# A change to a kernel

A Trainium2 kernel in Tile. Each change is traced through the code before it is run; then its result is given, and at the end why.

## The inputs

From the reference program:

~~~python
D_MODEL = 1024
BATCH = 1
SEQ = 512
DEPTH = 2
DEC_BATCH = 1
DEC_SEQ = 512
PAST_LEN = 128
ATT_HEADS = 8
ATT_KV_HEADS = 2
ATT_GROUP = ATT_HEADS // ATT_KV_HEADS
ATT_HEAD_DIM = 64
WINDOW = 128
ATT_BLOCK = 128
ROPE_THETA = 500000.0
ROPE_DIM = ATT_HEAD_DIM // 4
HG_HEADS = 8
HG_KEY_DIM = 64
HG_VAL_DIM = 64
HG_CHUNK = 64
D_FF = 4 * D_MODEL
ALPHA = (2 * DEPTH) ** 0.25
BETA = (8 * DEPTH) ** -0.25
LN_EPS = 1e-5
RMS_EPS = 1e-6
ATT_Q = ATT_HEADS * ATT_HEAD_DIM
ATT_KV = ATT_KV_HEADS * ATT_HEAD_DIM
HG_K = HG_HEADS * HG_KEY_DIM
HG_V = HG_HEADS * HG_VAL_DIM
SPLIT_SIZES = (ATT_Q, ATT_KV, ATT_KV, HG_K, HG_K, HG_K, HG_V, HG_V, D_MODEL, D_MODEL)
D_IN = sum(SPLIT_SIZES)
kernel_name = 'hybrid_gated_swa_hgrn2_encoder'
_drawn_inputs = setup_inputs
def setup_inputs(seed: int = 0) -> dict:
    key = jax.random.key(seed)
    ks = jax.random.split(key, 16)
    n = jax.random.normal
    f32 = jnp.float32
    return {
        'x_prompt': n(ks[0], (BATCH, SEQ, D_MODEL), f32),
        'x_sample': n(ks[1], (DEC_BATCH, DEC_SEQ, D_MODEL), f32),
        'w_in': n(ks[2], (DEPTH, D_MODEL, D_IN), f32) * D_MODEL ** -0.5,
        'att_sink': n(ks[3], (DEPTH, ATT_HEADS), f32) * 0.5,
        'hgrn_lb': n(ks[4], (DEPTH, 2, HG_K), f32) * 0.5,
        'hgrn_norm_g': 1.0 + 0.02 * n(ks[5], (DEPTH, HG_VAL_DIM), f32),
        'w_proj_att': n(ks[6], (DEPTH, ATT_Q, D_MODEL), f32) * ATT_Q ** -0.5,
        'w_proj_hgrn': n(ks[7], (DEPTH, HG_V, D_MODEL), f32) * HG_V ** -0.5,
        'w_out': n(ks[8], (DEPTH, D_MODEL, D_MODEL), f32) * (D_MODEL ** -0.5 * BETA),
        'ln1_g': 1.0 + 0.02 * n(ks[9], (DEPTH, D_MODEL), f32),
        'ln1_b': 0.02 * n(ks[10], (DEPTH, D_MODEL), f32),
        'w_ff1': n(ks[11], (DEPTH, D_MODEL, D_FF), f32) * D_MODEL ** -0.5,
        'w_ff2': n(ks[12], (DEPTH, D_FF, D_MODEL), f32) * (D_FF ** -0.5 * BETA),
        'ln2_g': 1.0 + 0.02 * n(ks[13], (DEPTH, D_MODEL), f32),
        'ln2_b': 0.02 * n(ks[14], (DEPTH, D_MODEL), f32),
    }
def setup_inputs(seed=0):
    import zlib
    import numpy as np
    out = dict(_drawn_inputs(seed))
    spreads = {}
    factors = {'att_sink': 8.0, 'hgrn_lb': 6.963, 'hgrn_norm_g': 8.0}
    for name, (base, spread) in spreads.items():
        noise = np.random.default_rng([zlib.crc32(name.encode()), seed]).standard_normal(out[name].shape)
        drawn = base * np.exp(spread * noise) if base else spread * noise
        out[name] = __import__('jax').numpy.asarray(drawn.astype(out[name].dtype))
    for name, factor in factors.items():
        out[name] = (out[name] * factor).astype(out[name].dtype)
    return out
~~~

## The kernel

This version passes the check below.

~~~python
from contextlib import ExitStack
import numpy as np
import concourse.bass as bass
import concourse.tile as tile
from concourse import mybir
from concourse._compat import with_exitstack
F32 = mybir.dt.float32
F32R = mybir.dt.float32r
U8 = mybir.dt.uint8
AF = mybir.ActivationFunctionType
ALU = mybir.AluOpType
AX = mybir.AxisListType
PSUM = bass.MemoryType.PSUM
DEPTH = 2
D = 1024
SEQ = 512
NG = 2
P = 128
KT = D // P
DFF = 4 * D
ALPHA = (2 * DEPTH) ** 0.25
LN_EPS = 1e-5
RMS_EPS = 1e-6
NEG = -1.0e30
ROPE_THETA = 500000.0
ROPE_DIM = 16
C_AQ, C_AK, C_AV = 0, 512, 640
C_HQ, C_FF, C_FB, C_HI, C_HG = 768, 1280, 1792, 2304, 2816
C_GA, C_GB = 3328, 4352
K_COS, K_SIN, K_MASK, K_ID, K_ONE, K_END = 0, 512, 1024, 1408, 1536, 1664
LEVELS = (1, 2, 4, 8, 16, 32, 64)
SHORT = LEVELS[:5]
CHUNKS = ((0, 1, 2), (3, 2, 1))
M_END = (1 + len(SHORT)) * 32
def shape_constants():
    half = ROPE_DIM // 2
    inv = np.power(
        np.float32(ROPE_THETA),
        -np.arange(0, ROPE_DIM, 2, dtype=np.float32) / np.float32(ROPE_DIM),
    ).astype(np.float32)
    ang = np.arange(SEQ, dtype=np.float32)[None, :] * inv[:, None]
    c = np.zeros((P, K_END), np.float32)
    m = np.zeros((P, M_END), np.float32)
    c[:, K_COS:K_COS + SEQ] = 1.0
    for r in range(P):
        d = r % 64
        if d < ROPE_DIM:
            c[r, K_COS:K_COS + SEQ] = np.cos(ang[d % half])
            c[r, K_SIN:K_SIN + SEQ] = np.sin(ang[d % half]) * (-1.0 if d < half else 1.0)
    q = np.arange(P)[:, None]
    j = np.arange(P)[None, :]
    c[:, K_MASK:K_MASK + P] = np.where(j >= q, 0.0, NEG)
    c[:, K_MASK + 2 * P:K_MASK + 3 * P] = np.where(j <= q, 0.0, NEG)
    c[:, K_ID:K_ID + P] = np.eye(P, dtype=np.float32)
    c[:, K_ONE:K_ONE + P] = np.where(q // 64 == j // 64, 1.0 / 64.0, 0.0)
    s = np.arange(P)[:, None]
    r = s % 32
    i = np.arange(32)[None, :]
    m[:, :32] = r == i
    for n, h in enumerate(SHORT):
        m[:, (n + 1) * 32:(n + 2) * 32] = (r // (2 * h) == i // (2 * h)) & (r // h != i // h)
    return c, m
@with_exitstack
def tile_encoder_trunk(
    ctx: ExitStack,
    tc: tile.TileContext,
    x_prompt, x_sample, w_in, att_sink, hgrn_lb, hgrn_norm_g, w_proj_att, w_proj_hgrn,
    w_out, ln1_g, ln1_b, w_ff1, w_ff2, ln2_g, ln2_b, cst, msk,
    y_prompt, y_sample,
):
    nc = tc.nc
    glob = ctx.enter_context(tc.tile_pool(name="glob", bufs=1))
    psum = ctx.enter_context(tc.tile_pool(name="psum", bufs=4, space=PSUM))
    dram = ctx.enter_context(tc.tile_pool(name="dram", bufs=1, space=bass.MemoryType.DRAM))
    xin = [x_prompt[0], x_sample[0]]
    yout = [y_prompt[0], y_sample[0]]
    x_res = dram.tile([NG * SEQ, D], F32, name="x_res")
    o_sp = [dram.tile([8, P, NG * SEQ], F32, name=f"o_sp{l}") for l in range(DEPTH)]
    gates = [dram.tile([2, KT, P, NG * SEQ], F32, name=f"gates{l}") for l in range(DEPTH)]
    def mm_ps():
        return psum.tile([P, 512], F32, tag="mm", name="mm")
    def sm_ps():
        return psum.tile([P, 512], F32, tag="sm", name="sm")
    def raw_tile():
        return glob.tile([P, 1024], F32, tag="raw", name="raw", bufs=3)
    def w_tile():
        return glob.tile([P, 2, 1024], F32R, tag="w", name="w", bufs=3)
    def slots(pool):
        return lambda: pool.tile([P, 2048], F32R, tag="X", name="X", bufs=8)
    ident = glob.tile([P, P], F32, name="ident")
    nc.scalar.dma_start(ident, cst[:, K_ID:K_ID + P])
    def split(hi, lo, src, eng=None, first=None):
        (first or nc.scalar.copy)(hi, src)
        (eng or nc.gpsimd).tensor_tensor(lo, src, hi.bitcast(F32), op=ALU.subtract)
    def pool_copy(dst, src):
        nc.gpsimd.tensor_scalar(dst, src, 1.0, None, op0=ALU.mult)
    def load_w(srcs, first=None, second=None):
        raw = raw_tile()
        rv = raw.rearrange("p (k n) -> p k n", n=P)
        k = 0
        for s in srcs:
            n = s.shape[0] // P
            nc.sync.dma_start(rv[:, k:k + n, :], s.rearrange("(k p) n -> p k n", p=P))
            k += n
        w = w_tile()
        split(w[:, 0, :k * P], w[:, 1, :k * P], raw[:, :k * P], second, first)
        return w.rearrange("p a (k n) -> p a k n", n=P)
    def mm3(ps, steps):
        n = len(steps)
        for i, (ah, al, bh, bl) in enumerate(steps):
            nc.tensor.matmul(ps, ah, bh, start=(i == 0), stop=False)
            nc.tensor.matmul(ps, ah, bl, start=False, stop=False)
            nc.tensor.matmul(ps, al, bh, start=False, stop=(i == n - 1))
    class Fm:
        def __init__(self, alloc):
            self.t = {
                (g, q, a): alloc().rearrange("p (k t) -> p k t", t=SEQ)
                for g in range(NG) for q in range(2) for a in range(2)
            }
        def at(self, g, k, a):
            return self.t[g, k // 4, a][:, k % 4, :]
        def put(self, j, nat):
            g, t0 = divmod(j * P, SEQ)
            for q in range(2):
                ps = sm_ps()
                for k in range(4):
                    nc.tensor.transpose(
                        ps[:, k * P:(k + 1) * P], nat[:, (4 * q + k) * P:(4 * q + k + 1) * P], ident
                    )
                pv = ps.rearrange("p (k t) -> p k t", t=P)
                hi = self.t[g, q, 0][:, :, t0:t0 + P]
                nc.scalar.copy(hi, pv)
                nc.vector.tensor_tensor(
                    self.t[g, q, 1][:, :, t0:t0 + P], pv, hi.bitcast(F32), op=ALU.subtract
                )
    def project(w, x, g, ks=range(KT)):
        ps = mm_ps()
        mm3(ps, [(w[:, 0, i], w[:, 1, i], x.at(g, k, 0), x.at(g, k, 1)) for i, k in enumerate(ks)])
        return ps
    def layer_norm(y, gb, st):
        s6 = st.tile([P, 2, nc.vector.BN_STATS_DIM], F32, tag="s6", name="s6", bufs=2)
        for n in range(2):
            nc.vector.bn_stats(s6[:, n], y[:, n * 512:(n + 1) * 512])
        mv = st.tile([P, nc.vector.BN_AGGR_DIM], F32, tag="mv", name="mv", bufs=2)
        nc.vector.bn_aggr(mv, s6)
        rs = st.tile([P, 1], F32, tag="rs", name="rs", bufs=2)
        nc.scalar.activation(out=rs, in_=mv[:, 1:2], func=AF.Sqrt, bias=LN_EPS)
        nc.vector.reciprocal(rs, rs)
        nb = st.tile([P, 1], F32, tag="nb", name="nb", bufs=2)
        nc.vector.tensor_scalar(nb, mv[:, 0:1], rs, -1.0, op0=ALU.mult, op1=ALU.mult)
        a, b = y[:, :512], y[:, 512:]
        nc.scalar.activation(out=b, in_=b, func=AF.Identity, bias=nb, scale=rs)
        nc.vector.scalar_tensor_tensor(a, a, mv[:, 0:1], gb[0][0], op0=ALU.subtract, op1=ALU.mult)
        nc.vector.tensor_tensor(b, b, gb[0][1], op=ALU.mult)
        nc.vector.scalar_tensor_tensor(a, a, rs, gb[1][0], op0=ALU.mult, op1=ALU.add)
        nc.gpsimd.tensor_tensor(b, b, gb[1][1], op=ALU.add)
    def gate_maker(l, x, pool):
        todo = [(w, m) for w in range(2) for m in range(KT)]
        def gate(n=1):
            for _ in range(n):
                if not todo:
                    return
                which, m = todo.pop(0)
                c0 = (C_GA, C_GB)[which] + m * P
                w = load_w([w_in[l][:, c0:c0 + P]])
                for g in range(NG):
                    gt = pool.tile([P, SEQ], F32, tag="gt", name="gt", bufs=2)
                    nc.scalar.activation(out=gt, in_=project(w, x, g), func=AF.Sigmoid)
                    nc.sync.dma_start(gates[l][which, m][:, g * SEQ:(g + 1) * SEQ], gt)
                    yield
        return gate
    def hgrn(l, x, gate):
        with tc.tile_pool(name=f"hg{l}", bufs=1) as hp:
            mk = hp.tile([P, M_END], U8, name="mk")
            mk_raw = raw_tile()
            nc.sync.dma_start(mk_raw[:, :M_END], msk)
            nc.vector.tensor_copy(mk, mk_raw[:, :M_END])
            ones = hp.tile([P, P], F32R, name="ones")
            nc.sync.dma_start(mk_raw[:, P * 2:P * 3], cst[:, K_ONE:K_ONE + P])
            nc.vector.tensor_copy(ones, mk_raw[:, P * 2:P * 3])
            bd = [hp.tile([P, 2, SEQ], F32, name=f"bd{g}") for g in range(NG)]
            near = [hp.tile([P, 4, 2, 32], F32, name=f"near{g}") for g in range(NG)]
            at = [hp.tile([P, 4, 2, P], F32, name=f"at{g}") for g in range(NG)]
            st = [hp.tile([P, 2, 3, P], F32, name=f"st{g}") for g in range(NG)]
            for t in bd + near + at + st:
                nc.gpsimd.memset(t, 0.0)
            def t2k(dt=F32):
                return hp.tile([P, SEQ], dt, tag="t2k", name="t2k", bufs=5)
            def prep(p, u):
                for col in (C_FF, C_FB, C_HQ, C_HI, C_HG):
                    if l == 0 and p == 0 and col == C_FF:
                        w = w_first
                    else:
                        w = load_w(
                            [w_in[l][:, col + p * P:col + (p + 1) * P]],
                            *((nc.vector.tensor_copy, nc.vector) if l == 0 and p == 0 and col in (C_FB,) else ()),
                        )
                    for g in range(NG):
                        ps = project(w, x, g)
                        r = u[g]
                        if col in (C_FF, C_FB):
                            d = int(col == C_FB)
                            if not d:
                                r["f"] = hp.tile([P, 2, SEQ], F32, tag="F", name="F", bufs=3)
                                r["k"] = hp.tile([P, 2, SEQ], F32, tag="K", name="K", bufs=4)
                            f = r["f"][:, 1 - d]
                            nc.scalar.activation(out=f, in_=ps, func=AF.Sigmoid)
                            if l:
                                nc.gpsimd.tensor_scalar(
                                    f, f, oml[:, d, p:p + 1], lb[:, d, p:p + 1], op0=ALU.mult, op1=ALU.add
                                )
                            nc.gpsimd.tensor_scalar(r["k"][:, d], f, -1.0, 1.0, op0=ALU.mult, op1=ALU.add)
                        elif col == C_HQ:
                            sg = t2k()
                            nc.scalar.activation(out=sg, in_=ps, func=AF.Sigmoid)
                            q = t2k()
                            nc.vector.scalar_tensor_tensor(
                                q, ps, 0.125, sg, op0=ALU.mult, op1=ALU.mult
                            )
                            r["q"] = hp.tile([P, 2, SEQ], F32, tag="Q", name="Q", bufs=4)
                            nc.vector.tensor_tensor(
                                r["q"], q.unsqueeze(1).to_broadcast([P, 2, SEQ]), r["f"], op=ALU.mult
                            )
                            r["q0"] = q
                        elif col == C_HI:
                            vt = t2k()
                            nc.scalar.copy(vt, ps)
                            ps = sm_ps()
                            for c in range(4):
                                s = slice(c * P, (c + 1) * P)
                                nc.tensor.transpose(ps[:, s], vt[:, s], ident)
                            v = hp.tile([P, 4, P], F32, tag="V", name="V", bufs=2)
                            nc.scalar.copy(v, ps)
                            r["v"] = v
                        else:
                            sg = t2k()
                            nc.scalar.activation(out=sg, in_=ps, func=AF.Sigmoid)
                            hg = hp.tile([P, SEQ], F32, tag="hg", name="hg", bufs=2)
                            nc.vector.tensor_tensor(hg, ps, sg, op=ALU.mult)
                            r["hg"] = hg
                        yield
            def keys(r, h):
                return bass.AP(
                    r["k"].tensor, r["k"].offset, [list(r["k"].ap[0]), [2 * h, SEQ // (2 * h)], [SEQ + h, 2], [1, h]]
                )
            def queries(r, h):
                return bass.AP(
                    r["q"].tensor, r["q"].offset, [list(r["q"].ap[0]), [2 * h, SEQ // (2 * h)], [SEQ + h, 2], [1, h]]
                )
            def spread(g, src):
                for e in range(2):
                    hs = slice(64 * e, 64 * e + 64)
                    dst = bd[g][hs, e, :]
                    if len(src.shape) == 4:
                        dst = dst.rearrange("p (n x h) -> p n x h", x=2, h=src.shape[3])
                    if e:
                        nc.vector.tensor_copy(dst, src[hs])
                    else:
                        nc.scalar.copy(dst, src[hs])
            def quads(g, lhs, swap):
                ps = sm_ps()
                for c in range(4):
                    for i in range(4):
                        o = c * P + 32 * (i ^ swap)
                        nc.tensor.matmul(
                            ps[32 * i:32 * i + 32, c * 64:(c + 1) * 64].rearrange("p (e t) -> p e t", e=2),
                            lhs(c, i), bd[g][:, :, o:o + 32], start=True, stop=True,
                            tile_position=(0, 32 * i),
                        )
                return ps
            def keep(g, ps, n):
                nc.vector.copy_predicated(
                    near[g].rearrange("p c e t -> p (c e) t"),
                    mk[:, n * 32:(n + 1) * 32].unsqueeze(1).to_broadcast([P, 8, 32]),
                    ps[:, :256].rearrange("p (c t) -> p c t", t=32),
                )
            def opening(g, r):
                kd = r["kd"] = hp.tile([P, SEQ], F32, tag="kx", name="kd", bufs=2)
                nc.vector.tensor_tensor(kd, r["k"][:, 0], r["k"][:, 1], op=ALU.add)
                spread(g, r["q0"])
            def diagonal(g, r):
                kd = r["kd"]
                keep(g, quads(g, lambda c, i: kd[:, c * P + 32 * i:c * P + 32 * i + 32], 0), 0)
            def short(g, r, n, h):
                spread(g, queries(r, h))
                kx = hp.tile([P, SEQ], F32, tag="kx", name="kx", bufs=2)
                nc.scalar.copy(kx.rearrange("p (n x h) -> p n x h", x=2, h=h), keys(r, h))
                ps = quads(g, lambda c, i: kx[:, c * P + 32 * i:c * P + 32 * i + 32], 0)
                keep(g, ps, n + 1)
            def middle(g, r):
                spread(g, queries(r, 32))
                ps = quads(
                    g, lambda c, i: r["k"][:, i % 2, c * P + 32 * i:c * P + 32 * i + 32], 1
                )
                A, N = at[g], near[g]
                for i in range(4):
                    hs = slice(32 * i, 32 * i + 32)
                    o = 32 * (i ^ 1)
                    eng = nc.scalar.copy if i % 2 else nc.vector.tensor_copy
                    eng(
                        A[hs, :, :, o:o + 32].rearrange("p c e t -> p (c e) t"),
                        ps[hs, :256].rearrange("p (c t) -> p c t", t=32),
                    )
                    nc.vector.tensor_copy(A[hs, :, :, hs], N[hs])
            def far(g, r):
                spread(g, queries(r, 64))
                ps = sm_ps()
                for c in range(4):
                    for d in range(2):
                        hs = slice(64 * d, 64 * d + 64)
                        o = c * P + 64 * (1 - d)
                        nc.tensor.matmul(
                            ps[hs, c * P:(c + 1) * P].rearrange("p (e t) -> p e t", e=2),
                            r["k"][:, d, c * P + 64 * d:c * P + 64 * d + 64],
                            bd[g][:, :, o:o + 64], start=True, stop=True,
                        )
                for d in range(2):
                    hs = slice(64 * d, 64 * d + 64)
                    nc.scalar.copy(
                        at[g][hs, :, :, 64 - 64 * d:128 - 64 * d].rearrange("p c e t -> p (c e) t"),
                        ps[hs].rearrange("p (c t) -> p c t", t=64),
                    )
            def grow(r, h):
                nb = SEQ // (2 * h)
                t = r["f"]
                qx = queries(r, h)
                tq = bass.AP(
                    t.tensor, t.offset + 1, [list(t.ap[0]), [2, nb], [2 * nb - 1, 2], [0, h]]
                )
                nc.vector.tensor_tensor(qx, qx, tq, op=ALU.mult)
                tv = t.rearrange("p d (n two) -> p d n two", two=2)
                for d in range(2):
                    kv = r["k"][:, d].rearrange("p (n two h) -> p n two h", two=2, h=h)[:, :, d]
                    nc.vector.tensor_tensor(
                        kv, kv, tv[:, 1 - d, :, 1 - d].unsqueeze(2).to_broadcast([P, nb, h]), op=ALU.mult
                    )
                nt = hp.tile([P, 2, nb], F32, tag=f"tot{h}", name="tot", bufs=2)
                nc.vector.tensor_tensor(nt, tv[:, :, :, 0], tv[:, :, :, 1], op=ALU.mult)
                r["f"] = nt
            def turn(g, d, r):
                ps = sm_ps()
                for i, c in enumerate(CHUNKS[d]):
                    nc.tensor.transpose(
                        ps[:, i * P:(i + 1) * P], r["k"][:, d, c * P:(c + 1) * P], ident
                    )
                kn = hp.tile([P, 3, P], F32, tag="kn", name="kn", bufs=2)
                (nc.vector.tensor_copy if d else nc.scalar.copy)(kn, ps[:, :3 * P])
                return kn
            def states(g, d, r, kn):
                S, v = st[g], r["v"]
                ps = sm_ps()
                for i, c in enumerate(CHUNKS[d]):
                    for e in range(2):
                        hs = slice(64 * e, 64 * e + 64)
                        nc.tensor.matmul(
                            ps[hs, i * 64:(i + 1) * 64], kn[:, i, hs], v[:, c, hs], start=True, stop=True
                        )
                for i, c in enumerate(CHUNKS[d]):
                    for e in range(2):
                        hs = slice(64 * e, 64 * e + 64)
                        dst = S[hs, d, i, hs]
                        src = ps[hs, i * 64:(i + 1) * 64]
                        if i == 0:
                            nc.vector.tensor_copy(dst, src)
                        else:
                            nc.vector.scalar_tensor_tensor(
                                dst, S[hs, d, i - 1, hs], r["f"][hs, 1 - d, c:c + 1], src,
                                op0=ALU.mult, op1=ALU.add,
                            )
            def finish(g, r):
                A, S, v = at[g], st[g], r["v"]
                po = sm_ps()
                for c in range(4):
                    s = slice(c * P, (c + 1) * P)
                    near_mm = [
                        (po[64 * e:64 * e + 64, s], v[:, c, 64 * e:64 * e + 64], A[:, c, e]) for e in range(2)
                    ]
                    state_mm = [
                        (po[:, s], S[:, d, i], r["q"][:, 1 - d, s])
                        for d, i in ((0, c - 1), (1, 2 - c)) if i >= 0
                    ]
                    for first, second in ((near_mm, state_mm),) if c % 2 == 0 else ((state_mm, near_mm),):
                        whole = len(first) if first is near_mm else 1
                        for i, (out, lhs, rhs) in enumerate(first):
                            nc.tensor.matmul(out, lhs, rhs, start=(i < whole), stop=False)
                        whole = len(second) if second is near_mm else 1
                        for i, (out, lhs, rhs) in enumerate(second):
                            nc.tensor.matmul(out, lhs, rhs, start=False, stop=(i >= len(second) - whole))
                sq = t2k()
                nc.scalar.activation(out=sq, in_=po, func=AF.Square)
                parts = [t2k(F32R) for _ in range(2)]
                nc.scalar.copy(parts[0], sq)
                nc.vector.tensor_tensor(parts[1], sq, parts[0].bitcast(F32), op=ALU.subtract)
                o = t2k()
                nc.vector.scalar_tensor_tensor(
                    o, po, normg[:, l:l + 1], r["hg"], op0=ALU.mult, op1=ALU.mult
                )
                r["o"], r["sq"] = o, parts
            def norm(p, u):
                rstd = []
                for r in u:
                    pm = sm_ps()
                    for a in range(2):
                        nc.tensor.matmul(pm, ones, r["sq"][a], start=(a == 0), stop=(a == 1))
                    rstd.append(t2k())
                    nc.scalar.activation(out=rstd[-1], in_=pm, func=AF.Ln, bias=RMS_EPS)
                for g, r in enumerate(u):
                    nc.scalar.activation(out=rstd[g], in_=rstd[g], func=AF.Exp, scale=-0.5)
                    nc.vector.tensor_tensor(r["o"], r["o"], rstd[g], op=ALU.mult)
                    nc.sync.dma_start(o_sp[l][4 + p][:, g * SEQ:(g + 1) * SEQ], r["o"])
            def units(p, u, prev):
                for g in range(NG):
                    opening(g, u[g])
                if prev:
                    norm(p - 1, prev)
                for g in range(NG):
                    diagonal(g, u[g])
                yield
                for n, h in enumerate(LEVELS):
                    for g in range(NG):
                        if h < 32:
                            short(g, u[g], n, h)
                        elif h == 32:
                            middle(g, u[g])
                        else:
                            far(g, u[g])
                        grow(u[g], h)
                    yield
                kn = None
                for g in range(NG):
                    for d in range(2):
                        nxt = turn(g, d, u[g])
                        if kn is not None:
                            states(*kn)
                        kn = (g, d, u[g], nxt)
                states(*kn)
                yield
                for g in range(NG):
                    finish(g, u[g])
                yield
            def blank():
                return [dict() for _ in range(NG)]
            u = blank()
            for _ in prep(0, u):
                pass
            prev = None
            for p in range(4):
                nu = blank()
                weave(units(p, u, prev), prep(p + 1, nu) if p < 3 else gate(5))
                prev, u = u, nu
            norm(3, prev)
    def weave(main, fill):
        for _ in main:
            next(fill, None)
        for _ in fill:
            pass
    def attention(l, x, gate):
        with tc.tile_pool(name=f"at{l}", bufs=1) as ap:
            tab = ap.tile([P, K_ID], F32, name="tab")
            nc.sync.dma_start(tab, cst[:, :K_ID])
            cos, sin = tab[:, K_COS:K_COS + SEQ], tab[:, K_SIN:K_SIN + SEQ]
            mask = tab[:, K_MASK:K_MASK + 3 * P]
            part = [ap.tile([P, SEQ], F32, name=f"part{i}") for i in range(2)]
            for t in part:
                nc.gpsimd.memset(t, 0.0)
            next_part = [0]
            def t2k():
                return ap.tile([P, SEQ], F32, tag="t2k", name="t2k", bufs=4)
            def rope_dup(ps, scale):
                q = t2k()
                nc.scalar.activation(out=q, in_=ps, func=AF.Copy, scale=scale)
                pr = part[next_part[0]]
                next_part[0] ^= 1
                for r in range(0, P, 64):
                    nc.sync.dma_start(pr[r:r + 8], q[r + 8:r + 16])
                    nc.sync.dma_start(pr[r + 8:r + 16], q[r:r + 8])
                t = t2k()
                nc.vector.tensor_tensor(t, pr, sin, op=ALU.mult)
                nc.vector.tensor_tensor(q, q, cos, op=ALU.mult)
                dup = []
                for e in range(2):
                    hs, os = slice(64 * e, 64 * e + 64), slice(64 - 64 * e, 128 - 64 * e)
                    z = ap.tile([P, SEQ], F32, tag="dup", name="dup", bufs=6)
                    nc.vector.tensor_tensor(z[hs], q[hs], t[hs], op=ALU.add)
                    nc.sync.dma_start(z[os], z[hs])
                    dup.append(z)
                return dup
            kst, vn, qst = {}, {}, {}
            def prep_k():
                w = load_w([w_in[l][:, C_AK:C_AK + P]])
                for g in range(NG):
                    for e, z in enumerate(rope_dup(project(w, x, g), 1.0)):
                        for a in range(2):
                            kst[g, e, a] = ap.tile([P, SEQ], F32R, name=f"kst{g}{e}{a}")
                        nc.scalar.copy(kst[g, e, 0], z)
                        nc.vector.tensor_tensor(
                            kst[g, e, 1], z, kst[g, e, 0].bitcast(F32), op=ALU.subtract
                        )
            def prep_v():
                w = load_w([w_in[l][:, C_AV:C_AV + P]])
                for g in range(NG):
                    vt = t2k()
                    nc.scalar.copy(vt, project(w, x, g))
                    ps = sm_ps()
                    for c in range(4):
                        s = slice(c * P, (c + 1) * P)
                        nc.tensor.transpose(ps[:, s], vt[:, s], ident)
                    vn[g] = ap.tile([P, 4, P], F32, name=f"vn{g}")
                    nc.scalar.copy(vn[g], ps)
            def prep_q(p):
                w = load_w([w_in[l][:, C_AQ + p * P:C_AQ + (p + 1) * P]])
                for g in range(NG):
                    qst[p, g] = []
                    for e, z in enumerate(rope_dup(project(w, x, g), 0.125)):
                        t = ap.tile([P, SEQ], F32R, tag="qs", name="qs", bufs=8)
                        nc.scalar.copy(t, z)
                        os = slice(64 - 64 * e, 128 - 64 * e)
                        nc.vector.tensor_tensor(t[os], z[os], t[os].bitcast(F32), op=ALU.subtract)
                        qst[p, g].append(t)
            def span(b):
                k0, k1 = max(b - 1, 0), min(b + 2, 4)
                return k0, k1, (k1 - k0) * P
            def scores(p, g):
                kv, qs = p // 2, qst[p, g]
                m = ap.tile([P, 3, 8], F32, tag="m", name="m", bufs=2)
                den = ap.tile([P, 2, 8], F32, tag="den", name="den", bufs=2)
                sc = {}
                for e in range(2):
                    h = l * 8 + 2 * p + e
                    for b in range(4):
                        k0, k1, n = span(b)
                        i = 4 * e + b
                        ps = sm_ps()
                        for a in range(2):
                            nc.tensor.matmul(
                                ps[:, :n], qs[e][:, b * P:(b + 1) * P],
                                kst[g, kv, a][:, k0 * P:k1 * P], start=(a == 0), stop=(a == 1),
                            )
                        s = ap.tile([P, 3 * P], F32, tag="s", name="s", bufs=16)
                        mo = (k0 - b + 1) * P
                        nc.vector.tensor_tensor_reduce(
                            s[:, :n], ps[:, :n], mask[:, mo:mo + n], 1.0,
                            sink[:, h:h + 1], ALU.add, ALU.max, m[:, 0, i:i + 1],
                        )
                        sc[e, b] = s
                nc.vector.tensor_scalar(m[:, 1], m[:, 0], -1.0, None, op0=ALU.mult)
                for e in range(2):
                    h = l * 8 + 2 * p + e
                    es = slice(4 * e, 4 * e + 4)
                    nc.vector.tensor_scalar(m[:, 2, es], m[:, 1, es], sink[:, h:h + 1], None, op0=ALU.add)
                nc.scalar.activation(out=m[:, 2], in_=m[:, 2], func=AF.Exp)
                for b in range(4):
                    n = span(b)[2]
                    for e in range(2):
                        i = 4 * e + b
                        nc.scalar.activation(
                            out=sc[e, b][:, :n], in_=sc[e, b][:, :n], func=AF.Exp,
                            bias=m[:, 1, i:i + 1], accum_out=den[:, 0, i:i + 1],
                        )
                nc.vector.tensor_tensor(den[:, 0], den[:, 0], m[:, 2], op=ALU.add)
                nc.vector.reciprocal(den[:, 1], den[:, 0])
                return sc, den
            def values(p, g, sc, den):
                kv = p // 2
                po = sm_ps()
                def turn(b):
                    n = span(b)[2]
                    pts = []
                    for e in range(2):
                        i = 4 * e + b
                        s = sc[e, b]
                        nc.vector.tensor_scalar(
                            s[:, :n], s[:, :n], den[:, 1, i:i + 1], None, op0=ALU.mult
                        )
                        ps = sm_ps()
                        for c in range(0, n, P):
                            nc.tensor.transpose(ps[:, c:c + P], s[:, c:c + P], ident)
                        pt = ap.tile([P, 3 * P], F32, tag="pt", name="pt", bufs=4)
                        nc.scalar.copy(pt[:, :n], ps[:, :n])
                        pts.append(pt)
                    return pts
                def weigh(b, pts):
                    k0, k1, n = span(b)
                    for c in range(k1 - k0):
                        for e in range(2):
                            nc.tensor.matmul(
                                po[64 * e:64 * e + 64, b * P:(b + 1) * P],
                                vn[g][:, k0 + c, 64 * kv:64 * kv + 64], pts[e][:, c * P:(c + 1) * P],
                                start=(c == 0), stop=(c == k1 - k0 - 1),
                            )
                pts = turn(0)
                for b in range(4):
                    nxt = turn(b + 1) if b < 3 else None
                    weigh(b, pts)
                    pts = nxt
                o = ap.tile([P, SEQ], F32, tag="o", name="o", bufs=2)
                nc.scalar.copy(o, po)
                nc.sync.dma_start(o_sp[l][p][:, g * SEQ:(g + 1) * SEQ], o)
            fill = gate(16)
            prep_k()
            prep_q(0)
            prep_v()
            next(fill, None)
            todo = [(p, g) for p in range(4) for g in range(NG)]
            live = {}
            for i, (p, g) in enumerate(todo):
                if i == 0:
                    live[0] = scores(p, g)
                if g == 0 and p < 3:
                    prep_q(p + 1)
                if i + 1 < len(todo):
                    live[i + 1] = scores(*todo[i + 1])
                values(p, g, *live.pop(i))
            for _ in fill:
                pass
    xpool = tc.tile_pool(name="X0", bufs=1)
    a_tile = slots(xpool.__enter__())
    xT = Fm(a_tile)
    with tc.tile_pool(name="x0", bufs=1) as x0:
        xs = []
        for j in range(8):
            if j == 4:
                w_first = load_w([w_in[0][:, C_FF:C_FF + P]], pool_copy)
            t = x0.tile([P, D], F32, name=f"x0{j}")
            g, r = divmod(j, 4)
            (nc.scalar if j % 2 else nc.sync).dma_start(t, xin[g][r * P:(r + 1) * P, :])
            xs.append(t)
        for j in range(8):
            xT.put(j, xs[j])
    sink = glob.tile([P, DEPTH * 8], F32, name="sink")
    nc.sync.dma_start(
        sink, att_sink.rearrange("l h -> (l h)").unsqueeze(0).to_broadcast([P, DEPTH * 8])
    )
    normg = glob.tile([P, DEPTH], F32, name="normg")
    for h in range(2):
        nc.sync.dma_start(normg[64 * h:64 * h + 64, :], hgrn_norm_g.rearrange("l e -> e l"))
    lb = glob.tile([P, 2, 4], F32, name="lb")
    oml = glob.tile([P, 2, 4], F32, name="oml")
    def lower_bounds():
        lbraw = raw_tile()[:, :DEPTH * 8].rearrange("p (l d q) -> p l d q", l=DEPTH, d=2)
        for l in range(DEPTH):
            for d in range(2):
                nc.sync.dma_start(lbraw[:, l, d, :], hgrn_lb[l, d].rearrange("(p q) -> q p", q=P))
        lmx = glob.tile([P, 2, 4], F32, name="lmx")
        lex = glob.tile([P, 2, 2, 4], F32, name="lex")
        nc.vector.tensor_tensor(lmx, lbraw[:, 0], lbraw[:, 1], op=ALU.max)
        for l in range(DEPTH):
            nc.vector.tensor_tensor(lex[:, l], lbraw[:, l], lmx, op=ALU.subtract)
        nc.scalar.activation(out=lex, in_=lex, func=AF.Exp)
        nc.vector.tensor_tensor(lmx, lex[:, 0], lex[:, 1], op=ALU.add)
        nc.vector.reciprocal(lmx, lmx)
        nc.vector.tensor_tensor(lb, lex[:, 1], lmx, op=ALU.mult)
        nc.vector.tensor_scalar(oml, lb, -1.0, 1.0, op0=ALU.mult, op1=ALU.add)
    def x_rows(l, j):
        g, r = divmod(j, 4)
        if l == 0:
            return xin[g][r * P:(r + 1) * P, :]
        return x_res[j * P:(j + 1) * P, :]
    for l in range(DEPTH):
        last = l == DEPTH - 1
        with tc.tile_pool(name=f"gt{l}", bufs=1) as gpool:
            gate = gate_maker(l, xT, gpool)
            hgrn(l, xT, gate)
            if not last:
                lower_bounds()
            attention(l, xT, gate)
        w_hg = [load_w([w_proj_hgrn[l][:, m * P:(m + 1) * P]]) for m in range(2)]
        oT = Fm(a_tile)
        for k in (4, 5, 6, 7, 0, 1, 2, 3):
            raw = raw_tile()
            nc.sync.dma_start(raw, o_sp[l][k])
            for g in range(NG):
                src = raw[:, g * SEQ:(g + 1) * SEQ]
                hi = oT.at(g, k, 0)
                nc.scalar.copy(hi, src)
                nc.vector.tensor_tensor(oT.at(g, k, 1), src, hi.bitcast(F32), op=ALU.subtract)
        xnext = tc.tile_pool(name=f"X{l + 1}", bufs=1, side=("right", "left")[l % 2])
        c_tile = slots(xnext.__enter__())
        with tc.tile_pool(name=f"ff{l}", bufs=1) as fp:
            def acc_tile():
                return fp.tile([P, D], F32, tag="acc", name="acc", bufs=8)
            def t512():
                return fp.tile([P, 512], F32, tag="t512", name="t512", bufs=5)
            mx = Fm(c_tile)
            branch = []
            for which, wp, ks in ((1, w_proj_hgrn, range(4, 8)), (0, w_proj_att, range(4))):
                for m_ in range(KT):
                    if which and m_ < len(w_hg):
                        w = w_hg[m_]
                    else:
                        w = load_w([wp[l][:, m_ * P:(m_ + 1) * P]])
                    if which:
                        branch.append(acc_tile())
                    for g in range(NG):
                        s = slice(g * SEQ, (g + 1) * SEQ)
                        gt = t512()
                        nc.sync.dma_start(gt, gates[l][which, m_][:, s])
                        ps = project(w, oT, g, ks)
                        b = branch[m_][:, s]
                        if which:
                            nc.vector.tensor_tensor(b, ps, gt, op=ALU.mult)
                            continue
                        nc.vector.tensor_tensor(gt, ps, gt, op=ALU.mult)
                        nc.vector.tensor_tensor(b, b, gt, op=ALU.add)
                        hi = mx.at(g, m_, 0)
                        nc.scalar.copy(hi, b)
                        nc.vector.tensor_tensor(mx.at(g, m_, 1), b, hi.bitcast(F32), op=ALU.subtract)
            def load_rows(src, eng=None, early=False):
                raw = raw_tile()
                nc.sync.dma_start(raw, src)
                t = w_tile() if early else a_tile().rearrange("p (a n) -> p a n", a=2)
                split(t[:, 0], t[:, 1], raw, eng)
                return t
            def load_ln(gain, bias):
                gb = []
                for v in (gain, bias):
                    hs = []
                    for n in range(2):
                        t = t512()
                        nc.sync.dma_start(
                            t, v[l, n * 512:(n + 1) * 512].unsqueeze(0).to_broadcast([P, 512])
                        )
                        hs.append(t)
                    gb.append(hs)
                return gb
            wo = [load_rows(w_out[l][k * P:(k + 1) * P, :], (nc.vector, nc.gpsimd)[k % 2]) for k in range(KT)]
            gb = load_ln(ln1_g, ln1_b)
            acc = []
            x1 = Fm(c_tile)
            lead = 2
            pend = {}
            def out_proj(j, n, k):
                if k == 0:
                    pend[j, n] = mm_ps()
                g, r = divmod(j, 4)
                ts = slice(r * P, (r + 1) * P)
                h = slice(n * 512, (n + 1) * 512)
                mh, ml = mx.at(g, k, 0)[:, ts], mx.at(g, k, 1)[:, ts]
                wh, wl = wo[k][:, 0, h], wo[k][:, 1, h]
                nc.tensor.matmul(pend[j, n], mh, wh, start=(k == 0), stop=False)
                nc.tensor.matmul(pend[j, n], ml, wh, start=False, stop=False)
                nc.tensor.matmul(pend[j, n], mh, wl, start=False, stop=(k == KT - 1))
            for j in range(8):
                y = acc_tile()
                nc.sync.dma_start(y, x_rows(l, j))
                if j == 0:
                    for k in range(KT):
                        for i in range(lead):
                            for n in range(2):
                                out_proj(i, n, k)
                for n in range(2):
                    h = slice(n * 512, (n + 1) * 512)
                    if j >= lead:
                        for k in range(KT):
                            out_proj(j, n, k)
                    nc.vector.scalar_tensor_tensor(
                        y[:, h], y[:, h], ALPHA, pend.pop((j, n)), op0=ALU.mult, op1=ALU.add
                    )
                layer_norm(y, gb, fp)
                acc.append(y)
                if j >= 4:
                    x1.put(j - 4, acc[j - 4])
            for j in range(8 - 4, 8):
                x1.put(j, acc[j])
            def ff1(f):
                w = load_w([w_ff1[l][:, f * P:(f + 1) * P]])
                hd = a_tile().rearrange("p (a g t) -> p a g t", a=2, g=NG)
                for g in range(NG):
                    ps = project(w, x1, g)
                    t = t512()
                    nc.scalar.activation(out=t, in_=ps, func=AF.Relu)
                    nc.vector.tensor_tensor(t, t, t, op=ALU.mult)
                    nc.scalar.copy(hd[:, 0, g], t)
                    nc.vector.tensor_tensor(
                        hd[:, 1, g], t, hd[:, 0, g].bitcast(F32), op=ALU.subtract
                    )
                return hd
            def ff2(j, fs, hid, w2, first):
                g, r = divmod(j, 4)
                ts = slice(r * P, (r + 1) * P)
                for n in range(2):
                    h = slice(n * 512, (n + 1) * 512)
                    ps = mm_ps()
                    mm3(ps, [
                        (hid[f][:, 0, g, ts], hid[f][:, 1, g, ts], w2[f][:, 0, h], w2[f][:, 1, h])
                        for f in fs
                    ])
                    nc.vector.scalar_tensor_tensor(
                        acc[j][:, h], acc[j][:, h], ALPHA if first else 1.0, ps,
                        op0=ALU.mult, op1=ALU.add,
                    )
            def load_w2(f, eng=None, early=False):
                return load_rows(w_ff2[l][f * P:(f + 1) * P, :], eng, early)
            NF = DFF // P
            hid, w2 = {}, {}
            for f in (0, 1):
                hid[f] = ff1(f)
                w2[f] = load_w2(f)
            for f0 in range(0, NF - 4, 2):
                nxt = (f0 + 2, f0 + 3)
                for f in nxt:
                    hid[f] = ff1(f)
                if f0 < NF - 6:
                    for f in nxt:
                        w2[f] = load_w2(f)
                for j in range(8):
                    ff2(j, (f0, f0 + 1), hid, w2, f0 == 0)
            fs = tuple(range(NF - 4, NF))
            for f in fs[2:]:
                hid[f] = ff1(f)
            for f in fs:
                w2[f] = load_w2(f, (nc.vector, nc.gpsimd)[f % 2], f < fs[2])
            gb = load_ln(ln2_g, ln2_b)
            if not last:
                xT = Fm(c_tile)
            def close(j):
                layer_norm(acc[j], gb, fp)
                g, r = divmod(j, 4)
                if last:
                    for n in range(2):
                        h = slice(n * 512, (n + 1) * 512)
                        (nc.sync, nc.scalar)[n].dma_start(yout[g][r * P:(r + 1) * P, h], acc[j][:, h])
                else:
                    nc.sync.dma_start(x_res[j * P:(j + 1) * P, :], acc[j])
                    xT.put(j, acc[j])
            for j in range(8):
                ff2(j, fs, hid, w2, False)
                if j >= 3:
                    close(j - 3)
            for j in range(8 - 3, 8):
                close(j)
        xpool.__exit__(None, None, None)
        xpool, a_tile = xnext, c_tile
    xpool.__exit__(None, None, None)
_INS = ['x_prompt', 'x_sample', 'w_in', 'att_sink', 'hgrn_lb', 'hgrn_norm_g', 'w_proj_att',
        'w_proj_hgrn', 'w_out', 'ln1_g', 'ln1_b', 'w_ff1', 'w_ff2', 'ln2_g', 'ln2_b']
_OUTS = [((1, 512, 1024), 'float32'), ((1, 512, 1024), 'float32')]
def kernel(**inputs):
    import numpy as _np
    import concourse.bacc as _bacc
    import concourse.tile as _tile
    from concourse import mybir as _mybir
    from concourse.bass_utils import run_bass_kernel_spmd as _run
    nc = _bacc.Bacc("TRN2", target_bir_lowering=False, num_devices=1)
    arrays, args = {}, []
    named = [(name, _np.ascontiguousarray(inputs[name])) for name in _INS]
    named += list(zip(("cst", "msk"), shape_constants()))
    for name, a in named:
        arrays[f"in_{name}_dram"] = a
        args.append(nc.dram_tensor(f"in_{name}_dram", a.shape, _mybir.dt.from_np(a.dtype), kind="ExternalInput").ap())
    for i, (shape, dtype) in enumerate(_OUTS):
        dt = _mybir.dt.from_np(_np.dtype(dtype))
        args.append(nc.dram_tensor(f"out_{i}_dram", shape, dt, kind="ExternalOutput").ap())
    with _tile.TileContext(nc) as tc:
        tile_encoder_trunk(tc, *args)
    r = _run(nc, [arrays], core_ids=[0])
    got = tuple(r.results[0][f"out_{i}_dram"] for i in range(len(_OUTS)))
    return got
~~~

## The check

Each version is built for the chip and then run in the instruction-level simulator with its race detector on. The run must end, and the outputs must be finite and agree with the reference within bounds. A version can fail by a data race, a semaphore race, a deadlock, NaN or inf, wrong values, a read of memory that it has not written, or a refusal by the build. The simulator fills memory that was never written with NaN and refuses most reads of bytes that still belong to an earlier tile. Tile gives a tile its slot at its first write; tiles of one tag take their slots in the order in which the code first writes them, while other ready work may be reordered; a deadlock over slots is found when the kernel is built. The race detector takes semaphore waits and drains, with what follows from them, as order. Queue order serves between TensorE's matmuls and transposes, except in the row-tile case below; on another engine it does not order a compute instruction's write after an earlier compute instruction's read, whatever the distance. It also counts as data races, when nothing orders them, two engines on one PSUM bank and 32-partition quadrant, reads included; two matmuls from different row tiles of one tiling mode into one bank and quadrant; and two Pool instructions in which different Q7 cores both read or both write the same 16 partitions, the cores being counted from each operand's start partition. A wait on an engine's compute instruction covers its earlier compute instructions. Most reads of SBUF or PSUM bytes last written under another tensor's name are refused, padding included.

## Change 1, to the kernel above

~~~diff
--- before.py
+++ after.py
@@ -29,9 +29,9 @@
 C_GA, C_GB = 3328, 4352
 K_COS, K_SIN, K_MASK, K_ID, K_ONE, K_END = 0, 512, 1024, 1408, 1536, 1664
 LEVELS = (1, 2, 4, 8, 16, 32, 64)
-SHORT = LEVELS[:5]
+SHORT = LEVELS[1:5]
 CHUNKS = ((0, 1, 2), (3, 2, 1))
-M_END = (1 + len(SHORT)) * 32
+M_END = len(SHORT) * 32
 def shape_constants():
     half = ROPE_DIM // 2
     inv = np.power(
@@ -56,9 +56,8 @@
     s = np.arange(P)[:, None]
     r = s % 32
     i = np.arange(32)[None, :]
-    m[:, :32] = r == i
     for n, h in enumerate(SHORT):
-        m[:, (n + 1) * 32:(n + 2) * 32] = (r // (2 * h) == i // (2 * h)) & (r // h != i // h)
+        m[:, n * 32:(n + 1) * 32] = (r // (2 * h) == i // (2 * h)) & (r // h != i // h)
     return c, m
 @with_exitstack
 def tile_encoder_trunk(
@@ -186,6 +185,43 @@
                 nc.gpsimd.memset(t, 0.0)
             def t2k(dt=F32):
                 return hp.tile([P, SEQ], dt, tag="t2k", name="t2k", bufs=5)
+            def couple(r, q):
+                same, other = t2k(), t2k()
+                nc.vector.tensor_tensor(same, r["k"][:, 0], r["k"][:, 1], op=ALU.add)
+                nc.vector.tensor_tensor(same, same, q, op=ALU.mult)
+                swapped = bass.AP(
+                    r["k"].tensor, r["k"].offset + SEQ + 1,
+                    [list(r["k"].ap[0]), [2, SEQ // 2], [-SEQ - 1, 2]],
+                )
+                nc.vector.tensor_tensor(
+                    other.rearrange("p (n x) -> p n x", x=2), queries(r, 1)[:, :, :, 0], swapped, op=ALU.mult
+                )
+                parts = []
+                for w in (same, other):
+                    hi = t2k(F32R)
+                    nc.scalar.copy(hi, w)
+                    lo = w.bitcast(F32R)
+                    nc.vector.tensor_tensor(lo, w, hi.bitcast(F32), op=ALU.subtract)
+                    parts.append((hi, lo))
+                return parts
+            def attend_pair(r, vt):
+                ox = hp.tile([P, SEQ], F32, tag="ox", name="ox", bufs=2)
+                xs = []
+                for n, (hi, lo) in enumerate(r["pair"]):
+                    ps = sm_ps()
+                    nc.tensor.matmul(ps, ones, hi, start=True, stop=False)
+                    nc.tensor.matmul(ps, ones, lo, start=False, stop=True)
+                    v = vt
+                    if n:
+                        ps = ps.rearrange("p (n x) -> p n x", x=2)
+                        v = bass.AP(vt.tensor, vt.offset + 1, [list(vt.ap[0]), [2, SEQ // 2], [-1, 2]])
+                    x = ox if n else t2k()
+                    xs.append(x)
+                    if n:
+                        x = x.rearrange("p (n x) -> p n x", x=2)
+                    nc.vector.scalar_tensor_tensor(x, ps, 64.0, v, op0=ALU.mult, op1=ALU.mult)
+                nc.gpsimd.tensor_tensor(ox, ox, xs[0], op=ALU.add)
+                r["ox"] = ox
             def prep(p, u):
                 for col in (C_FF, C_FB, C_HQ, C_HI, C_HG):
                     if l == 0 and p == 0 and col == C_FF:
@@ -201,7 +237,7 @@
                         if col in (C_FF, C_FB):
                             d = int(col == C_FB)
                             if not d:
-                                r["f"] = hp.tile([P, 2, SEQ], F32, tag="F", name="F", bufs=3)
+                                r["f"] = hp.tile([P, 2, SEQ], F32, tag="F", name="F", bufs=2)
                                 r["k"] = hp.tile([P, 2, SEQ], F32, tag="K", name="K", bufs=4)
                             f = r["f"][:, 1 - d]
                             nc.scalar.activation(out=f, in_=ps, func=AF.Sigmoid)
@@ -221,7 +257,7 @@
                             nc.vector.tensor_tensor(
                                 r["q"], q.unsqueeze(1).to_broadcast([P, 2, SEQ]), r["f"], op=ALU.mult
                             )
-                            r["q0"] = q
+                            r["pair"] = couple(r, q)
                         elif col == C_HI:
                             vt = t2k()
                             nc.scalar.copy(vt, ps)
@@ -232,6 +268,7 @@
                             v = hp.tile([P, 4, P], F32, tag="V", name="V", bufs=2)
                             nc.scalar.copy(v, ps)
                             r["v"] = v
+                            attend_pair(r, vt)
                         else:
                             sg = t2k()
                             nc.scalar.activation(out=sg, in_=ps, func=AF.Sigmoid)
@@ -274,19 +311,12 @@
                     mk[:, n * 32:(n + 1) * 32].unsqueeze(1).to_broadcast([P, 8, 32]),
                     ps[:, :256].rearrange("p (c t) -> p c t", t=32),
                 )
-            def opening(g, r):
-                kd = r["kd"] = hp.tile([P, SEQ], F32, tag="kx", name="kd", bufs=2)
-                nc.vector.tensor_tensor(kd, r["k"][:, 0], r["k"][:, 1], op=ALU.add)
-                spread(g, r["q0"])
-            def diagonal(g, r):
-                kd = r["kd"]
-                keep(g, quads(g, lambda c, i: kd[:, c * P + 32 * i:c * P + 32 * i + 32], 0), 0)
             def short(g, r, n, h):
                 spread(g, queries(r, h))
                 kx = hp.tile([P, SEQ], F32, tag="kx", name="kx", bufs=2)
                 nc.scalar.copy(kx.rearrange("p (n x h) -> p n x h", x=2, h=h), keys(r, h))
                 ps = quads(g, lambda c, i: kx[:, c * P + 32 * i:c * P + 32 * i + 32], 0)
-                keep(g, ps, n + 1)
+                keep(g, ps, n)
             def middle(g, r):
                 spread(g, queries(r, 32))
                 ps = quads(
@@ -386,14 +416,15 @@
                         whole = len(second) if second is near_mm else 1
                         for i, (out, lhs, rhs) in enumerate(second):
                             nc.tensor.matmul(out, lhs, rhs, start=False, stop=(i >= len(second) - whole))
+                o = t2k()
+                nc.vector.tensor_tensor(o, po, r["ox"], op=ALU.add)
                 sq = t2k()
-                nc.scalar.activation(out=sq, in_=po, func=AF.Square)
+                nc.scalar.activation(out=sq, in_=o, func=AF.Square)
                 parts = [t2k(F32R) for _ in range(2)]
                 nc.scalar.copy(parts[0], sq)
                 nc.vector.tensor_tensor(parts[1], sq, parts[0].bitcast(F32), op=ALU.subtract)
-                o = t2k()
                 nc.vector.scalar_tensor_tensor(
-                    o, po, normg[:, l:l + 1], r["hg"], op0=ALU.mult, op1=ALU.mult
+                    o, o, normg[:, l:l + 1], r["hg"], op0=ALU.mult, op1=ALU.mult
                 )
                 r["o"], r["sq"] = o, parts
             def norm(p, u):
@@ -410,13 +441,11 @@
                     nc.sync.dma_start(o_sp[l][4 + p][:, g * SEQ:(g + 1) * SEQ], r["o"])
             def units(p, u, prev):
                 for g in range(NG):
-                    opening(g, u[g])
+                    grow(u[g], 1)
                 if prev:
                     norm(p - 1, prev)
-                for g in range(NG):
-                    diagonal(g, u[g])
                 yield
-                for n, h in enumerate(LEVELS):
+                for n, h in enumerate(LEVELS[1:]):
                     for g in range(NG):
                         if h < 32:
                             short(g, u[g], n, h)
~~~

### Trace

1. The diff, hunk by hunk.
 - `SHORT = LEVELS[1:5]`, `M_END = len(SHORT) * 32`: the mask goes from 192 columns to 128.
 - `m[:, n * 32:(n + 1) * 32]`: the diagonal mask goes, and the index of a level mask's block drops from `n + 1` to `n`.
 - `couple` and `attend_pair` are new: tag `t2k` (bufs 5), new tag `ox` (bufs 2), PSUM tag `sm` (bufs 4), reading `r["k"]`, `r["q"]`, `ones`.
 - Tag `F`: bufs 3 becomes 2.
 - C_HQ: `r["q0"] = q` becomes `r["pair"] = couple(r, q)`.
 - C_HI: `attend_pair(r, vt)` is added.
 - `opening` and `diagonal` go; `keep(g, ps, n)` replaces `n + 1`.
 - `finish`: `o = po + r["ox"]`, then the square and the gain read `o`.
 - `units`: `grow(u[g], 1)` goes first, and the loop runs over `LEVELS[1:]`.

2. Masks. SHORT is (2, 4, 8, 16), so M_END is 128. `enumerate(LEVELS[1:])` gives n=0 for h=2 and n=3 for h=16; `keep` reads columns 0:32 and 96:128, matching the host's layout. `mk_raw[:, P * 2:P * 3]` starts at column 256, past the mask. The DMA of `msk` follows the shape of the new constant. These indices agree.

3. `near` without the diagonal write. Each `near` tile is zeroed by `nc.gpsimd.memset(t, 0.0)`, and the predicated copies touch only pairs of levels 2 to 16. The diagonal and the h=1 entries stay zero, so `middle` copies defined bytes. Their contribution must come from `ox`.

4. The arithmetic of `couple`. `queries(r, 1)` places (n, x) at x·512 + 2n + x. Thus x=0 reads index 0 of `r["q"]` at token 2n, and x=1 reads index 1 at token 2n+1. `swapped` begins at 513 with steps 2 and -513: x=0 reads k[1, 2n+1], and x=1 reads k[0, 2n]. The old `keys(r, 1)` put k[0, 2n] at token 2n and k[1, 2n+1] at token 2n+1, so each query meets its neighbour's key, the same product as level 1. `same` is (k0 + k1)·q, the old diagonal.
 The matmul with `ones` (1/64 per 64-row block) sums each head, and `64.0` undoes the scale. For n=1, `v` starts at offset 1 with steps 2 and -1: tokens 1, 0, 3, 2, ending at 511, 510, all within the row. The values stand up.

5. Operands. `same`, `other`, `q` and `k` are SBUF on the Vector engine; the `scalar_tensor_tensor` in `attend_pair` has one PSUM input, `ps`. The Pool add reads `ox` and `xs[0]`, both SBUF, as the Trainium skill's PSUM page requires, since GpSimd cannot touch PSUM. `lo = w.bitcast(F32R)` is the same tile as `w`, written in place by the subtract before the matmul reads it. No illegal PSUM operand shows.

6. Tag `F` at two slots. prep(0) first-writes F for g=0 and g=1: two slots. In `units`, `grow(u[g], 1)` for both g reads `r["f"]` and replaces it with `tot1` before the first yield; the `r["q"]` multiply is one of the earlier readers. `weave` runs `next(fill, None)` only after that yield, so the next F tiles find their slots' last readers already in front. The question whether two are too few closes there.

7. Tag `t2k` at five slots: does `couple` fit? prep(0, u) is run alone, by `for _ in prep(0, u)`, so no other user of `t2k` interferes. C_FF and C_FB take none. For C_HQ, g=0, the first writes go in order:
 - `sg`: slot 1.
 - `q`: slot 2; after it `sg` has no later reader, so slot 1 can free.
 - `same`: slot 3.
 - `other`: slot 4.
 - `hi` for `same`: slot 5 (or 1).
 - `hi` for `other`: the remaining free one.
 `q` is last read by the `r["q"]` multiply and `same * q`, so its slot frees as well.
 Left live are `same` and `other` (as the two `lo`) and two `hi`: four tiles kept in `r["pair"]`. Their last readers are the matmuls `nc.tensor.matmul(ps, ones, hi, ...)` and `(ps, ones, lo, ...)` in `attend_pair`, run under C_HI. One slot is free.

8. The order of the next trips. The loop is `for col in (...)` outside and `for g in range(NG)` inside, so C_HQ g=1 comes before C_HI g=0. For C_HQ g=1:
 - `sg = t2k()` first-written by the Sigmoid: the fifth and last slot.
 - `q = t2k()` first-written by `scalar_tensor_tensor(q, ps, 0.125, sg, ...)`, which reads `sg`. `sg` cannot be released before this instruction runs, so it needs a sixth slot.
 The four tiles of g=0 plus `sg` hold all five.

9. Can the scheduler bring g=0's `attend_pair` matmuls forward, since other ready work may be reordered? They need `ones`, `hi`, `lo`, which are ready, and a PSUM tile of tag `sm`. In C_HI g=0 the code first writes another `sm` tile: `nc.tensor.transpose(ps[:, s], vt[:, s], ident)`. Tiles of one tag are first written in code order, so the pair's `ps` follows that transpose tile. The transpose reads `vt`, and `vt = t2k()` is first-written by `nc.scalar.copy(vt, ps)`, behind g=1's `q`, `same`, `other` and two `hi` in tag `t2k`.
 The loop therefore closes: `q` of g=1 waits for a slot of g=0's pair; the pair is released by `attend_pair`'s matmuls; their `sm` tile waits behind the transposes; these wait for `vt`; `vt` waits behind `q` of g=1. Having four `sm` buffers does not help, because the order of first writes is what holds.

10. Does something release a slot earlier? Before the change only `q` of each g outlived C_HQ. Now `r["pair"]` holds the tiles with no copy to another tag, and `lo` reuses `w`'s slot rather than ending it. Even if g=1's `q` were placed, its `same`, `other` and two `hi` would want four more. No line in between reads the pair for the last time.

11. The remaining places, briefly. `ox` has two slots and two live tiles per p; p+1's `attend_pair` writes come during `units(p)` while `finish` still reads the old `ox` at the end. `prep(p + 1)` has ten trips: C_HI g=0 and g=1 are trips 7 and 8, pulled at the seventh and eighth yields of `units`. Those yields (after the opening, six levels, the states) put trip 8 after `states` and before `finish`. So `ox` of p+1 would want slots whose readers come later in the code, another slot wait that is also exposed, though `hg` and `V` stand in a similar position and later work may be reordered. It need not be decided, because step 9 is met earlier, in prep(0). `finish` itself reads `po` on the Vector engine with one PSUM input, and `o` is written before its readers.

12. Forecast. The arithmetic, masks, PSUM operands and tag `F` hold. The slot cycle of tag `t2k` in prep(0), layer 0, at C_HQ of g=1 does not depend on timing: five slots are held while a sixth is needed, and the release lies behind it. A deadlock over slots is expected when the kernel is built, before any value can be computed.

Verdict before the run: it deadlocks (chance of passing: 4 in 100).

### Result

The version deadlocked.

~~~text
DeadlockException: Deadlock detected!
Tile t2k_445 (needed by I-446, InstTensorScalarPtr from kernel.py::253) is waiting for a slot of tag 't2k' (without tag= or offset=, a tile's tag is its name) of pool 'hg0' (bufs=5); all of that tag's slots are held by t2k_407, t2k_408, t2k_412, t2k_415, t2k_443.
Tile w_968 (needed by I-969, InstTensorCopy from kernel.py::92) is waiting for a slot of tag 'w' (without tag= or offset=, a tile's tag is its name) of pool 'glob' (bufs=3); all of that tag's slots are held by w_557, w_630, w_801.
Tile raw_1463 (needed by I-1464, InstDMACopy from kernel.py::102) is waiting for a slot of tag 'raw' (without tag= or offset=, a tile's tag is its name) of pool 'glob' (bufs=3); all of that tag's slots are held by raw_1155, raw_1374, raw_966.
Tile mm_589 (needed by I-590, InstMatmult from kernel.py::110) is waiting for a slot of tag 'mm' (without tag= or offset=, a tile's tag is its name) of pool 'psum' (bufs=4); all of that tag's slots are held by mm_418, mm_465, mm_510, mm_560.
If the tiles on a line above must be live at the same time, raise bufs= for their tag or give some of them another tag.
  line 883, in kernel: with _tile.TileContext(nc) as tc:
~~~

## Trying a fix

Step 8 found it; step 9 gives the cycle. `t2k_445` is `q` of C_HQ g=1; `t2k_407`, `t2k_408`, `t2k_412`, `t2k_415` are g=0's four `pair` tiles, and `t2k_443` is g=1's `sg`. The repair tried here shrinks the pair and keeps `ox` clear of step 11's slot wait.

~~~diff
--- before.py
+++ after.py
@@ -185,5 +185,5 @@
                 nc.gpsimd.memset(t, 0.0)
             def t2k(dt=F32):
-                return hp.tile([P, SEQ], dt, tag="t2k", name="t2k", bufs=5)
+                return hp.tile([P, SEQ], dt, tag="t2k", name="t2k", bufs=7)
             def couple(r, q):
                 same, other = t2k(), t2k()
@@ -197,30 +197,19 @@
                     other.rearrange("p (n x) -> p n x", x=2), queries(r, 1)[:, :, :, 0], swapped, op=ALU.mult
                 )
-                parts = []
-                for w in (same, other):
-                    hi = t2k(F32R)
-                    nc.scalar.copy(hi, w)
-                    lo = w.bitcast(F32R)
-                    nc.vector.tensor_tensor(lo, w, hi.bitcast(F32), op=ALU.subtract)
-                    parts.append((hi, lo))
-                return parts
+                return same, other
             def attend_pair(r, vt):
-                ox = hp.tile([P, SEQ], F32, tag="ox", name="ox", bufs=2)
-                xs = []
-                for n, (hi, lo) in enumerate(r["pair"]):
+                same, other = r["pair"]
+                for n, x in enumerate((same, other)):
                     ps = sm_ps()
-                    nc.tensor.matmul(ps, ones, hi, start=True, stop=False)
-                    nc.tensor.matmul(ps, ones, lo, start=False, stop=True)
+                    nc.tensor.matmul(ps, ones.bitcast(F32), x, start=True, stop=True)
                     v = vt
                     if n:
                         ps = ps.rearrange("p (n x) -> p n x", x=2)
                         v = bass.AP(vt.tensor, vt.offset + 1, [list(vt.ap[0]), [2, SEQ // 2], [-1, 2]])
-                    x = ox if n else t2k()
-                    xs.append(x)
                     if n:
                         x = x.rearrange("p (n x) -> p n x", x=2)
                     nc.vector.scalar_tensor_tensor(x, ps, 64.0, v, op0=ALU.mult, op1=ALU.mult)
-                nc.gpsimd.tensor_tensor(ox, ox, xs[0], op=ALU.add)
-                r["ox"] = ox
+                nc.gpsimd.tensor_tensor(same, same, other, op=ALU.add)
+                r["ox"] = same
             def prep(p, u):
                 for col in (C_FF, C_FB, C_HQ, C_HI, C_HG):
~~~

Full F32 matmuls need no split, so a pair is two tiles, and its sum stays in `same`. Dropping tag `ox` pays for two more `t2k` slots: equal space. The woven `prep` peaks at seven: two old sums, four pair tiles, `vt`. `finish` starts beside four sums; g=1's `parts` wait for `norm`'s g=0 matmuls, which can run ahead. Two `sm` tiles wait on `V`, leaving two. That tight count and the backward-step patterns are the risks; a pass is likelier. Chance of passing: 80 in 100.

The patched version passed the check.

The pass bears out the slot cycle and shows that seven slots are enough, not that seven is the least; the patched version was not run on a chip. It cures the fault: each pair holds two tiles instead of four, and `t2k` has seven slots. It gives up the `hi`/`lo` split of the pair sums for one F32 matmul each. No run tested seven slots, the F32 matmuls or the dropped `ox` tag alone.

## Why change 1 failed

The rule has two parts: by the check, tiles of one tag are first written in code order; and a slot comes free only after its tile's last access. If every slot of the tag is held and each holder's last reader is, or waits behind, the first write that needs a slot, no reordering helps.

Before the change only `q` outlived C_HQ, two tiles for both g, so C_HQ of g=1 and `vt` found room in five slots.

On a chip. The build stops while the instructions are being ordered, so no program exists and nothing reaches a chip.

The trace in hindsight. The forecast was right, by the right cause; steps 7 to 9 decided it.

Step 11 errs in "though `hg` and `V` stand in a similar position". In this version `units` yields nine times, and the ninth follows `finish`; C_HG is trips 9 and 10, so `hg` of p+1 comes after `finish`. Only `V`, in trips 7 and 8, comes before it.

Its doubt about `ox` with two slots is not settled: it was not run apart from this fault. The patched version has no tag `ox`; its sums live in `t2k`. It keeps tag `F` at two, so step 6 held.

To carry over. When a change keeps tiles of a shared tag alive from one stage to the next, count them for every inner trip that runs before the stage that last reads them, add the temporaries live in each such trip and in that stage, and compare each count with `bufs`.
